# A change to a kernel

A Trainium2 kernel in Tile for eight cores. Each change is traced through the code before it is run; then its result is given, and at the end why.

## The inputs

From the reference program:

~~~python
D_MODEL = 1024
BATCH = 1
SEQ = 1024
DEPTH = 1
GRID_W = 64
HEAD_DIM_A = 128
N_Q_HEADS_A = 8
N_KV_HEADS_A = 2
ROPE_THETA = 10000.0
Q_BLOCK = 128
HEAD_DIM_B = 64
N_HEADS_PER_DIL = 4
DIL_PAIRS = ((128, 1), (512, 4), (2048, 16))
N_HEADS_B = N_HEADS_PER_DIL * len(DIL_PAIRS)
BAND_BLOCK = 64
N_REL_BUCKETS = 32
REL_MAX_DIST = 1024
D_FF = 4 * D_MODEL
D_PLE = 256
NORM_EPS = 1e-6
NEG_INF = -1e30
SPLIT_SIZES = (
    N_Q_HEADS_A * HEAD_DIM_A,
    N_KV_HEADS_A * HEAD_DIM_A,
    N_KV_HEADS_A * HEAD_DIM_A,
    N_HEADS_B * HEAD_DIM_B,
    N_HEADS_B * HEAD_DIM_B,
    N_HEADS_B * HEAD_DIM_B,
    D_MODEL,
    D_MODEL,
)
D_IN_PROJ = sum(SPLIT_SIZES)
kernel_name = "hybrid_gqa_axialrope_dilated_swa_sqrelu_ple"
_drawn_inputs = setup_float32
def setup_float32(seed: int = 0) -> dict:
    key = jax.random.key(0)
    ks = jax.random.split(key, 20)
    f32 = jnp.float32
    def w(k, shape, fan_in):
        return jax.random.normal(k, shape, f32) * (fan_in ** -0.5)
    def gain(k, shape):
        return 1.0 + 0.05 * jax.random.normal(k, shape, f32)
    return {
        "x": jax.random.normal(ks[0], (BATCH, SEQ, D_MODEL), f32),
        "p": jax.random.normal(ks[1], (DEPTH, BATCH, SEQ, D_PLE), f32),
        "norm_mix_g": gain(ks[2], (DEPTH, D_MODEL)),
        "w_in": w(ks[3], (DEPTH, D_MODEL, D_IN_PROJ), D_MODEL),
        "b_gate": 0.02 * jax.random.normal(ks[4], (DEPTH, 2 * D_MODEL), f32),
        "q_norm_g": gain(ks[5], (DEPTH, HEAD_DIM_A)),
        "k_norm_g": gain(ks[6], (DEPTH, HEAD_DIM_A)),
        "rel_bias": 0.5 * jax.random.normal(ks[7], (N_REL_BUCKETS, N_HEADS_B), f32),
        "w_out_a": w(ks[8], (DEPTH, N_Q_HEADS_A * HEAD_DIM_A, D_MODEL), N_Q_HEADS_A * HEAD_DIM_A),
        "w_out_b": w(ks[9], (DEPTH, N_HEADS_PER_DIL * HEAD_DIM_B, D_MODEL), N_HEADS_PER_DIL * HEAD_DIM_B),
        "w_out": w(ks[10], (DEPTH, D_MODEL, D_MODEL), D_MODEL),
        "norm_mlp_g": gain(ks[11], (DEPTH, D_MODEL)),
        "w_ff1": w(ks[12], (DEPTH, D_MODEL, D_FF), D_MODEL),
        "w_ff2": w(ks[13], (DEPTH, D_FF, D_MODEL), D_FF),
        "norm_ple_g": gain(ks[14], (DEPTH, D_MODEL)),
        "w_ple_gate": w(ks[15], (DEPTH, D_MODEL, D_MODEL), D_MODEL),
        "w_ple": w(ks[16], (DEPTH, D_PLE, D_MODEL), D_PLE),
        "final_norm_g": gain(ks[17], (D_MODEL,)),
    }
def setup_float32(seed=0):
    import zlib
    import numpy as np
    out = dict(_drawn_inputs(seed))
    spreads = {}
    factors = {'norm_mix_g': 8.0,
     'b_gate': 8.0,
     'q_norm_g': 8.0,
     'k_norm_g': 8.0,
     'norm_ple_g': 200.0,
     'norm_mlp_g': 6.028,
     'p': 3.615,
     'w_ple_gate': 5.135,
     'w_ple': 3.623}
    for name, (base, spread) in spreads.items():
        noise = np.random.default_rng([zlib.crc32(name.encode()), seed]).standard_normal(out[name].shape)
        drawn = base * np.exp(spread * noise) if base else spread * noise
        out[name] = __import__('jax').numpy.asarray(drawn.astype(out[name].dtype))
    for name, factor in factors.items():
        out[name] = (out[name] * factor).astype(out[name].dtype)
    return out
def setup_inputs():
    return {k: jnp.asarray(v).astype(jnp.bfloat16) for k, v in setup_float32(0).items()}
~~~

## The kernel

This version passes the check below. Lines that stand in the diff are not repeated here, as marked.

~~~python
import math
# ... lines 2 to 7 stand in the diff
ACT = mybir.ActivationFunctionType
ALU = mybir.AluOpType
AX = mybir.AxisListType
EPS = 1e-6
NEG = -1e30
# ... lines 13 to 19 stand in the diff
    n = np.abs(rel)
    large = me + (np.log(np.maximum(n, 1) / me) / math.log(1024 / me) * (nb - me)).astype(np.int32)
    return ret + np.where(n < me, n, np.minimum(large, nb - 1)).astype(np.int32)
def _consts():
    inv = np.power(np.float32(10000.0), -np.arange(0, 64, 2, dtype=np.float32) / np.float32(64))
    rope = np.zeros((8, 128, 2, 128), np.float32)
    for c in range(8):
        r = 8 * np.arange(128) + RHO[c]
        for half, pos in ((0, r // 64), (1, r % 64)):
            ang = pos.astype(np.float32)[:, None] * inv[None, :]
            co, si = np.cos(ang), np.sin(ang)
            b = 64 * half
            rope[c, :, 0, b:b + 32] = co
            rope[c, :, 0, b + 32:b + 64] = co
            rope[c, :, 1, b:b + 32] = -si
            rope[c, :, 1, b + 32:b + 64] = si
    oh = np.zeros((33, 1408), np.float32)
    for v in range(640):
        o = v - 320
        oh[_bucket(np.array(o)) if abs(o) <= 64 else 32, v] = 1
    for v in range(512):
        o = v - 256
        oh[_bucket(np.array(o * 4)) if abs(o) <= 64 else 32, 640 + v] = 1
    for v in range(256):
        d = v - 128
        ok = d % 2 == 0 and abs(d // 2) <= 64
        oh[_bucket(np.array(d // 2 * 16)) if ok else 32, 1152 + v] = 1
    ident = np.concatenate([np.eye(128), np.eye(128)[::-1]], 1).astype(np.float32)
    b16 = ml_dtypes.bfloat16
    return rope.reshape(8, 128, 256), oh.astype(b16), np.ascontiguousarray(ident).astype(b16)
def kernel(tc, ins, outs):
    nc = tc.nc
    pe, dve, act, pool, sp = nc.tensor, nc.vector, nc.scalar, nc.gpsimd, nc.sync
    out = outs[0]
    rope_np, oh_np, id_np = _consts()
    rope_d = nc.inline_tensor(rope_np, name="rope_tab")
    oh_d = nc.inline_tensor(oh_np, name="onehot_tab")
    id_d = nc.inline_tensor(id_np, name="ident_tab")
    def sync_dep(frm, to):
# ... lines 59 to 68 stand in the diff
        cp = es.enter_context(tc.sbuf_pool(name="cst", bufs=1))
        wp = es.enter_context(tc.sbuf_pool(name="wts", bufs=10))
        tp2 = es.enter_context(tc.sbuf_pool(name="tmp2", bufs=2))
        dp = es.enter_context(tc.tile_pool(name="drm", bufs=1, space=bass.MemoryType.DRAM))
        pmm = es.enter_context(tc.psum_pool(name="pmm", bufs=2))
        pS = es.enter_context(tc.psum_pool(name="pS", bufs=2))
        ptp = es.enter_context(tc.psum_pool(name="ptp", bufs=2))
        def mmt(nm="mm"):
            return pmm.tile([128, 512], F32, name=nm, tag="mm")
        def St(nm="S"):
# ... lines 79 to 96 stand in the diff
        dve.tensor_copy(IH[:], ident[:, 0:128])
# ... lines 98 to 124 stand in the diff
            ms = cp.tile([128, w], F32, name=nm + "_ms")
            dve.tensor_scalar(ms[:], ss, 1.0 / n, EPS, ALU.mult, ALU.add)
# ... lines 127 to 147 stand in the diff
            pool.tensor_tensor(tabs[:, n, 0, :], rope[:, 0:128], qkg[:, n, :], ALU.mult)
            gv = qkg[:, n, :].rearrange("p (a b f) -> p a b f", a=2, b=2)
            tv = tabs[:, n, 1, :].rearrange("p (a b f) -> p a b f", a=2, b=2)
            rv = rope[:, 128:256].rearrange("p (a b f) -> p a b f", a=2, b=2)
            for b in range(2):
                pool.tensor_tensor(tv[:, :, b, :], rv[:, :, b, :], gv[:, :, 1 - b, :], ALU.mult)
            if sc != 1.0:
                pool.tensor_scalar(tabs[:, n], tabs[:, n], sc, None, ALU.mult)
        def rope_apply(ps, n, nh, dst, nm):
            a = tp2.tile([128, nh, 128], F32, name=nm + "_a", tag="ropea")
            b = tp2.tile([128, nh, 128], F32, name=nm + "_b", tag="ropeb")
            dve.tensor_tensor(a[:], ps, tabs[:, n, 0, :].unsqueeze(1).to_broadcast([128, nh, 128]), ALU.mult)
            pv = ps.rearrange("p h (a b f) -> p h a b f", a=2, b=2)
            bv = b[:].rearrange("p h (a b f) -> p h a b f", a=2, b=2)
            tv = tabs[:, n, 1, :].rearrange("p (a b f) -> p a b f", a=2, b=2)
            for s in range(2):
                dve.tensor_tensor(bv[:, :, :, s, :], pv[:, :, :, 1 - s, :], tv[:, :, s, :].unsqueeze(1).to_broadcast([128, nh, 2, 32]), ALU.mult)
            return a, b
        kv = mmt("kv")
        for k in range(8):
            pe.matmul(kv[:], lhsT=hT[:, k, :], rhs=w_kv[:, k, :], start=k == 0, stop=k == 7)
        mineA = cp.tile([128, 512], FH, name="mineA")
        ssk = cp.tile([128, 2], F32, name="ssk")
        for g in range(2):
            act.activation(junk[:, 0:128], kv[:, 128 * g:128 * g + 128], ACT.Square, accum_out=ssk[:, g:g + 1])
        act.activation(mineA[:, 256:512], kv[:, 256:512], ACT.Copy)
        rsk = rstd_of(ssk[:], 128, 2, "nk")
        ka, kb_ = rope_apply(kv[:, 0:256].rearrange("p (h d) -> p h d", h=2), 1, 2, None, "kr")
        dve.tensor_tensor(ka[:], ka[:], kb_[:], ALU.add)
        krot = cp.tile([128, 2, 128], FH, name="krot")
        dve.tensor_tensor(krot[:], ka[:], rsk[:].unsqueeze(2).to_broadcast([128, 2, 128]), ALU.mult)
        tk = tpt("tk")
# ... lines 180 to 190 stand in the diff
            for k in range(8):
                pe.matmul(q[:], lhsT=hT[:, k, :], rhs=wq[:, k, :], start=k == 0, stop=k == 7)
            for g in range(4):
                act.activation(junk[:, 0:128], q[:, 128 * g:128 * g + 128], ACT.Square, accum_out=ssq[:, 4 * half + g:4 * half + g + 1])
            qa, qb_ = rope_apply(q[:].rearrange("p (h d) -> p h d", h=4), 0, 4, None, "qr")
            qrot = tp2.tile([128, 4, 128], FH, name="qrot", tag="qrot")
            dve.tensor_tensor(qrot[:], qa[:], qb_[:], ALU.add)
            tq = tpt("tq")
            for g in range(4):
# ... lines 200 to 213 stand in the diff
        def projT(w, ncol, nm):
            ps = mmt(nm)
            for j in range(ncol // 128):
                for k in range(8):
# ... lines 218 to 242 stand in the diff
                m = min(512, n - s)
                bp = mmt("bp")
# ... lines 245 to 275 stand in the diff
            if scale is not None:
                nb = tp2.tile([128, 1], F32, name="negb", tag="negb")
                dve.tensor_tensor(nb[:], nm_[:], scale, ALU.mult)
            else:
                nb = nm_
            P = tp2.tile([128, 1024], FH, name="P", tag="P")
            l = tp2.tile([128, 1], F32, name="l", tag="l")
            act.activation(P[:, 0:w], S[:, 0:w], ACT.Exp, bias=nb[:], scale=scale if scale is not None else 1.0, accum_out=l[:])
            rl = tp2.tile([128, 1], F32, name="rl", tag="rl")
            dve.reciprocal(rl[:], l[:])
            Pn = tp2.tile([128, 1024], FH, name="Pn", tag="Pn")
            dve.tensor_scalar(Pn[:, 0:w], P[:, 0:w], rl[:, 0:1], None, ALU.mult)
            t = tpt("tP")
            for c in range(w // 128):
                pe.transpose(t[:, 128 * c:128 * c + 128], Pn[:, 128 * c:128 * c + 128], IH)
            PT = tp2.tile([128, 1024], FH, name="PT", tag="PT")
            hw = (w // 256) * 128
            dve.tensor_copy(PT[:, 0:hw], t[:, 0:hw])
            act.activation(PT[:, hw:w], t[:, hw:w], ACT.Copy)
            return PT
        oT = cp.tile([128, 8, 128], FH, name="oT")
        for hd in range(8):
            g = hd // 4
            S = St()
            for c in range(2):
                pe.matmul(S[:, 512 * c:512 * c + 512], lhsT=QT[:, hd, :], rhs=gA[:, 4 * c:4 * c + 4, 128 * g:128 * g + 128], start=True, stop=True)
            PT = softmax(S, 1024, rsq[:, hd:hd + 1], "A")
            o = mmt("o")
# ... lines 304 to 311 stand in the diff
                j, po = 2 * jj + hf, 64 * hf
# ... lines 313 to 348 stand in the diff
            for j in range(4):
                for k in range(8):
                    pe.matmul(ya[:, 128 * j:128 * j + 128], lhsT=woa[c][:, k, 128 * j:128 * j + 128], rhs=oT[:, k, :], start=k == 0, stop=k == 7)
            m1 = tp2.tile([128, 512], F32, name="m1", tag="ropea")
            dve.scalar_tensor_tensor(m1[:], tg[:, 4 * c:4 * c + 4, :].rearrange("p a r -> p (a r)"), 1.0, ya[:], ALU.add, ALU.mult)
            yb = mmt("yb")
            for j in range(4):
                for k in range(2):
                    n0 = 512 * c + 128 * j
                    pe.matmul(yb[:, 128 * j:128 * j + 128], lhsT=wob[:, k, n0:n0 + 128], rhs=oTB[:, k, :], start=k == 0, stop=k == 1)
# ... lines 359 to 448 stand in the diff
            sp.dma_start(out=ov[:, b], in_=al[:, :, b, :])
~~~

## The check

Each version is built for the chip and then run in the instruction-level simulator with its race detector on. The run must end, and the outputs must be finite and agree with the reference within bounds. A version can fail by a data race, a semaphore race, a deadlock, NaN or inf, wrong values, a read of memory that it has not written, or a refusal by the build. The simulator fills memory that was never written with NaN and refuses most reads of bytes that still belong to an earlier tile. Tile gives a tile its slot at its first write; tiles of one tag take their slots in the order in which the code first writes them, while other ready work may be reordered; a deadlock over slots is found when the kernel is built. The race detector takes semaphore waits and drains, with what follows from them, as order. Queue order serves between TensorE's matmuls and transposes, except in the row-tile case below; on another engine it does not order a compute instruction's write after an earlier compute instruction's read, whatever the distance. It also counts as data races, when nothing orders them, two engines on one PSUM bank and 32-partition quadrant, reads included; two matmuls from different row tiles of one tiling mode into one bank and quadrant; and two Pool instructions in which different Q7 cores both read or both write the same 16 partitions, the cores being counted from each operand's start partition. A wait on an engine's compute instruction covers its earlier compute instructions. Most reads of SBUF or PSUM bytes last written under another tensor's name are refused, padding included.

## Change 1, to the kernel above

~~~diff
--- before.py
+++ after.py
@@ -2,6 +2,8 @@
 import numpy as np
 import ml_dtypes
 from concourse import mybir, bass
+from concourse.libnrt import TRN2_NUM_CORES_PER_NODE as NODE, PhysicalAddress, get_dma_mask_from_physical, logical_to_physical_core_id
+from concourse.kernels.custom_comms.operand import DstId, remote_transfer
 F32 = mybir.dt.float32
 BF = mybir.dt.bfloat16
 FH = mybir.dt.float16
@@ -13,7 +15,17 @@
 RHO = [4 * (c & 1) + (c >> 1) for c in range(8)]
 CORES = [list(range(8))]
 def input_shard_spec():
-    return {}
+    return {"w_ff1": (None, None, "hbm"), "w_ff2": (None, "hbm", None)}
+def _p2p(tc, cc, slot, dst, src, peer):
+    for arm in tc.SwitchCoreId([mybir.EngineType.Pool], n=2 * NODE):
+        lg = arm.logical % NODE
+        q = lg - lg % 8 + peer(lg % 8)
+        to = logical_to_physical_core_id(q, arm.node_id_4 & 1, trn_type="TRN2")
+        pa = PhysicalAddress.from_phys(to)
+        mask = get_dma_mask_from_physical(arm.pa.phys, to)
+        assert mask == 0xFFFF
+        cc.remote_dma_fused([remote_transfer(dst_ids=[DstId(rid=pa.rid, pnc=pa.pnc)], dma_engine_mask=mask, remote_sem=cc.sems[slot].sem, src=src, dst=dst)])
+    cc.wait_inc(cc.sems[slot], 16, acquire=[dst])
 def _bucket(rel):
     nb, me = 16, 8
     ret = (rel > 0).astype(np.int32) * nb
@@ -59,10 +71,7 @@
         tc.add_manual_dep(frm.ins, to.ins.name, mybir.DependencyInfo(mybir.DependencyClass.Sync, mybir.DependencyReason.DATA), reason="pace")
     spid = sp.partition_id()
     srho = sp.snap((spid % 2) * 4 + spid // 2, min_val=0, max_val=7)
-    apid = act.partition_id()
-    arho = act.snap((apid % 2) * 4 + apid // 2, min_val=0, max_val=7)
-    ar4 = act.snap(apid // 2, min_val=0, max_val=3)
-    ae = act.snap(apid % 2, min_val=0, max_val=1)
+    se = sp.snap(spid % 2, min_val=0, max_val=1)
     import contextlib
     es = contextlib.ExitStack()
     with es:
@@ -79,18 +88,47 @@
             return pS.tile([128, 1024], F32, name=nm, tag="S")
         def tpt(nm="tp", dt=FH):
             return ptp.tile([128, 1024], dt, name=nm, tag="tp")
-        def wload(src, a, b, nm):
+        hist = []
+        def wload(src, a, b, nm, after=None):
             t = wp.tile([128, 4096], BF, name=nm, tag="w")
             v = t[:, 0:a * b].rearrange("p (a b) -> p a b", a=a)
             d = sp.dma_start(out=v, in_=src)
+            if len(hist) >= 3:
+                sync_dep(hist[-3], d)
+            if after is not None:
+                sync_dep(after, d)
+            hist.append(d)
             return v, d
+        gA = cp.tile([128, 8, 512], FH, name="gA", tag="gAh")
+        gB_ = cp.tile([128, 4112], FH, name="gB", tag="gBx")
+        gB = gB_[:, 0:4096].rearrange("p (r f) -> p r f", r=8)
+        pool.memset(gB_[:, 4096:4112], 0.0)
+        rB1 = cp.tile([128, 512], FH, name="rB1")
+        rh2 = cp.tile([128, 8, 128], BF, name="rh2")
+        ry = cp.tile([128, 1024], F32, name="ry")
+        allo = cp.tile([128, 8, 1024], BF, name="allo")
+        cc = es.enter_context(tc.collective(replica_groups=CORES, shared_outs=[gA[:], gB, rB1[:], rh2[:], ry[:], allo[:]], sems=6))
         x_t = cp.tile([128, 1024], BF, name="x_t")
         xr = ins["x"][0].rearrange("(i r) d -> i r d", r=8)
         sp.dma_start(out=x_t[:].unsqueeze(1), in_=xr[:, bass.ds(srho, 1), :])
         w_in = ins["w_in"][0].rearrange("(p k) n -> p k n", k=8)
         w_kv, _ = wload(w_in[:, :, 1024:1536], 8, 512, "w_kv")
+        relb = cp.tile([33, 12], BF, name="relb")
+        pool.memset(relb[32:33, :], NEG)
+        sp.dma_start(out=relb[0:32, :], in_=ins["rel_bias"][:, :])
+        oh = cp.tile([33, 1408], BF, name="oh")
+        sp.dma_start(out=oh[:], in_=oh_d[:, :])
         w_q0, _ = wload(w_in[:, :, 0:512], 8, 512, "w_q0")
         w_q1, _ = wload(w_in[:, :, 512:1024], 8, 512, "w_q1")
+        w_kb0, _ = wload(w_in[:, :, 2304:2816], 8, 512, "w_kb0")
+        vrows = cp.tile([32, 128], BF, name="vrows")
+        sp.dma_start(out=vrows[0:16, :], in_=ins["b_gate"][0].rearrange("(j p) -> j p", p=128))
+        sp.dma_start(out=vrows[16:24, :], in_=ins["norm_mlp_g"][0].rearrange("(j p) -> j p", p=128))
+        sp.dma_start(out=vrows[24:32, :], in_=ins["norm_ple_g"][0].rearrange("(j p) -> j p", p=128))
+        p_t = cp.tile([128, 256], BF, name="p_t")
+        sp.dma_start(out=p_t[:].unsqueeze(1), in_=ins["p"][0, 0].rearrange("(i r) d -> i r d", r=8)[:, bass.ds(srho, 1), :])
+        fgb = cp.tile([128, 1024], BF, name="fgb")
+        sp.dma_start(out=fgb[:], in_=ins["final_norm_g"][:].unsqueeze(0).to_broadcast([128, 1024]))
         ident = cp.tile([128, 256], BF, name="ident")
         act.dma_start(out=ident[:], in_=id_d[:, :])
         IH = cp.tile([128, 128], FH, name="IH")
@@ -98,27 +136,12 @@
         IH = IH[:]
         I, J = ident[:, 0:128], ident[:, 128:256]
         rope = cp.tile([128, 256], F32, name="rope")
-        act.dma_start(out=rope[:].unsqueeze(1), in_=rope_d[:, :, :].rearrange("c i k -> i c k")[:, bass.ds(apid, 1), :])
+        sp.dma_start(out=rope[:].unsqueeze(1), in_=rope_d[:, :, :].rearrange("c i k -> i c k")[:, bass.ds(spid, 1), :])
         gmix = cp.tile([128, 8], BF, name="gmix")
         act.dma_start(out=gmix[:], in_=ins["norm_mix_g"][0].rearrange("(p k) -> p k", k=8))
         qkg = cp.tile([128, 2, 128], BF, name="qkg")
         act.dma_start(out=qkg[:, 0, :], in_=ins["q_norm_g"][0:1, :].partition_broadcast(128) if False else ins["q_norm_g"][0:1, :].to_broadcast([128, 128]))
         act.dma_start(out=qkg[:, 1, :], in_=ins["k_norm_g"][0:1, :].to_broadcast([128, 128]))
-        relb = cp.tile([33, 12], BF, name="relb")
-        pool.memset(relb[32:33, :], NEG)
-        act.dma_start(out=relb[0:32, :], in_=ins["rel_bias"][:, :])
-        oh = cp.tile([33, 1408], BF, name="oh")
-        act.dma_start(out=oh[:], in_=oh_d[:, :])
-        gmlp = cp.tile([128, 8], BF, name="gmlp")
-        act.dma_start(out=gmlp[:], in_=ins["norm_mlp_g"][0].rearrange("(p k) -> p k", k=8))
-        gple = cp.tile([128, 8], BF, name="gple")
-        act.dma_start(out=gple[:], in_=ins["norm_ple_g"][0].rearrange("(p k) -> p k", k=8))
-        bgr = cp.tile([16, 128], BF, name="bgr")
-        act.dma_start(out=bgr[:], in_=ins["b_gate"][0].rearrange("(j p) -> j p", p=128))
-        p_t = cp.tile([128, 256], BF, name="p_t")
-        act.dma_start(out=p_t[:].unsqueeze(1), in_=ins["p"][0, 0].rearrange("(i r) d -> i r d", r=8)[:, bass.ds(arho, 1), :])
-        fgb = cp.tile([128, 1024], BF, name="fgb")
-        act.dma_start(out=fgb[:], in_=ins["final_norm_g"][:].unsqueeze(0).to_broadcast([128, 1024]))
         mhalf = cp.tile([128, 8], F32, name="mhalf")
         pool.memset(mhalf[:], -0.5)
         def rstd_of(ss, n, w, nm):
@@ -127,21 +150,28 @@
             r = cp.tile([128, w], F32, name=nm + "_rs")
             pool.tensor_tensor(r[:], ms[:], mhalf[:, 0:w], ALU.pow)
             return r
-        def transpose_cols(src, g, nm, dt=BF):
-            t = tpt(nm + "_tp", dt)
-            sv = src.rearrange("r (p k) -> r p k", k=8)
-            for k in range(8):
-                pe.transpose(t[:, 128 * k:128 * k + 128], sv[:, :, k], I if dt is BF else IH)
-            o = cp.tile([128, 8, 128], dt, name=nm, tag="hTx")
-            dve.tensor_tensor(o[:], t[:].rearrange("p (k r) -> p k r", k=8), g.unsqueeze(2).to_broadcast([128, 8, 128]), ALU.mult)
-            return o
-        junk = cp.tile([128, 1024], F32, name="junk")
+        def rstd_parts(parts, nm):
+            ms = cp.tile([128, 1], F32, name=nm + "_ms")
+            dve.scalar_tensor_tensor(ms[:], parts[:, 0:1], EPS, parts[:, 1:2], ALU.add, ALU.add)
+            r = cp.tile([128, 1], F32, name=nm + "_rs")
+            pool.tensor_tensor(r[:], ms[:], mhalf[:, 0:1], ALU.pow)
+            return r
+        def transpose_half(o, src, g, half, nm, dt, perm):
+            t = ptp.tile([128, 512], dt, name=nm + "_tp", tag="tp")
+            for k in range(4):
+                kk = 4 * half + k
+                col = src.rearrange("r (p k) -> r p k", k=8)[:, :, kk] if perm else src[:, 128 * kk:128 * kk + 128]
+                pe.transpose(t[:, 128 * k:128 * k + 128], col, I if dt is BF else IH)
+            dve.tensor_tensor(o[:, 4 * half:4 * half + 4, :], t[:].rearrange("p (k r) -> p k r", k=4), g[:, 4 * half:4 * half + 4].unsqueeze(2).to_broadcast([128, 4, 128]), ALU.mult)
+        junk = cp.tile([128, 1024], BF, name="junk")
         ss0 = cp.tile([128, 1], F32, name="ss0")
         act.activation(junk[:], x_t[:], ACT.Square, accum_out=ss0[:])
         rs0 = rstd_of(ss0[:], 1024, 1, "n0")
         h = cp.tile([128, 1024], FH, name="h", tag="hb")
         dve.tensor_scalar(h[:], x_t[:], rs0[:, 0:1], None, ALU.mult)
-        hT = transpose_cols(h[:], gmix[:], "hT", FH)
+        hT = cp.tile([128, 8, 128], FH, name="hT")
+        for half in range(2):
+            transpose_half(hT, h[:], gmix[:], half, "hT", FH, True)
         tabs = cp.tile([128, 2, 2, 128], F32, name="tabs")
         qs = 128.0 ** -0.5
         for n, sc in ((1, 1.0), (0, qs)):
@@ -180,11 +210,9 @@
         for g in range(2):
             pe.transpose(tk[:, 128 * g:128 * g + 128], krot[:, g, :], IH)
         evk = dve.tensor_copy(mineA[:, 0:256], tk[:, 0:256])
-        gA = cp.tile([128, 8, 512], FH, name="gA", tag="gAh")
-        with tc.collective(replica_groups=CORES, shared_outs=[gA[:]], sems=1) as cc:
-            inc = cc.remote_dma_broadcast_einops(gA[:], mineA[:], remote_sem=cc.sems[0], repeat="R p f -> S p R f")
-            cc.wait_inc(cc.sems[0], inc, acquire=[gA[:]])
-        QT = cp.tile([128, 8, 128], FH, name="QT")
+        inc = cc.remote_dma_broadcast_einops(gA[:], mineA[:], remote_sem=cc.sems[0], repeat="R p f -> S p R f")
+        cc.wait_inc(cc.sems[0], inc, acquire=[gA[:]])
+        QT = cp.tile([128, 8, 128], FH, name="QT", tag="QTx")
         ssq = cp.tile([128, 8], F32, name="ssq")
         for half, wq in enumerate((w_q0, w_q1)):
             q = mmt("q")
@@ -200,14 +228,13 @@
                 pe.transpose(tq[:, 128 * g:128 * g + 128], qrot[:, g, :], IH)
             act.activation(QT[:, 4 * half:4 * half + 4, :], tq[:, 0:512].rearrange("p (h r) -> p h r", h=4), ACT.Copy)
         rsq = rstd_of(ssq[:], 128, 8, "nq")
-        w_kb0, d0 = wload(w_in[:, :, 2304:2816], 8, 512, "w_kb0")
-        sync_dep(d0, evk)
+        w_vb0, _ = wload(w_in[:, :, 3072:3584], 8, 512, "w_vb0", after=evk)
         w_kb1, _ = wload(w_in[:, :, 2816:3072], 8, 256, "w_kb1")
-        w_vb0, _ = wload(w_in[:, :, 3072:3584], 8, 512, "w_vb0")
         w_vb1, _ = wload(w_in[:, :, 3584:3840], 8, 256, "w_vb1")
         w_qb0, _ = wload(w_in[:, :, 1536:2048], 8, 512, "w_qb0")
         w_qb1, _ = wload(w_in[:, :, 2048:2304], 8, 256, "w_qb1")
-        mineB = cp.tile([128, 1024], FH, name="mineB")
+        mineB = cp.tile([128, 512], FH, name="mineB")
+        mineB1 = cp.tile([128, 512], FH, name="mineB1")
         kT2 = cp.tile([128, 2, 128], FH, name="kT2")
         v2 = cp.tile([128, 256], FH, name="v2")
         QTB = cp.tile([128, 6, 128], FH, name="QTB")
@@ -218,25 +245,15 @@
                     pe.matmul(ps[:, 128 * j:128 * j + 128], lhsT=w[:, k, 128 * j:128 * j + 128], rhs=hT[:, k, :], start=k == 0, stop=k == 7)
             return ps
         ps = projT(w_kb0, 512, "kb0")
-        act.activation(mineB[:, 512:1024], ps[:], ACT.Copy)
-        ps = projT(w_kb1, 256, "kb1")
-        act.activation(kT2[:], ps[:, 0:256].rearrange("p (a r) -> p a r", a=2), ACT.Copy)
+        act.activation(mineB[:, 256:512], ps[:, 0:256], ACT.Copy)
+        dve.tensor_copy(mineB1[:, 256:512], ps[:, 256:512])
         ps = mmt("vb0")
         for k in range(8):
             pe.matmul(ps[:], lhsT=hT[:, k, :], rhs=w_vb0[:, k, :], start=k == 0, stop=k == 7)
-        evb = act.activation(mineB[:, 0:512], ps[:], ACT.Copy)
-        ps = mmt("vb1")
-        for k in range(8):
-            pe.matmul(ps[:, 0:256], lhsT=hT[:, k, :], rhs=w_vb1[:, k, :], start=k == 0, stop=k == 7)
-        act.activation(v2[:], ps[:, 0:256], ACT.Copy)
-        gB = cp.tile([128, 8, 1024], FH, name="gB", tag="big")
-        with tc.collective(replica_groups=CORES, shared_outs=[gB[:]], sems=1) as cc:
-            inc = cc.remote_dma_broadcast_einops(gB[:], mineB[:], remote_sem=cc.sems[0], repeat="R p f -> S p R f")
-            cc.wait_inc(cc.sems[0], inc, acquire=[gB[:]])
-        ps = projT(w_qb0, 512, "qb0")
-        act.activation(QTB[:, 0:4, :], ps[:].rearrange("p (a r) -> p a r", a=4), ACT.Copy, scale=0.125)
-        ps = projT(w_qb1, 256, "qb1")
-        act.activation(QTB[:, 4:6, :], ps[:, 0:256].rearrange("p (a r) -> p a r", a=2), ACT.Copy, scale=0.125)
+        evb = act.activation(mineB[:, 0:256], ps[:, 0:256], ACT.Copy)
+        dve.tensor_copy(mineB1[:, 0:256], ps[:, 256:512])
+        inc = cc.remote_dma_broadcast_einops(gB, mineB[:], remote_sem=cc.sems[1], repeat="R p f -> S p R f")
+        cc.wait_inc(cc.sems[1], inc, acquire=[gB])
         vec = cp.tile([4, 1408], BF, name="vec")
         for grp, (o, n) in enumerate(((0, 640), (640, 512), (1152, 256))):
             for s in range(0, n, 512):
@@ -245,31 +262,51 @@
                 pe.matmul(bp[0:4, 0:m], lhsT=relb[:, 4 * grp:4 * grp + 4], rhs=oh[:, o + s:o + s + m], start=True, stop=True)
                 act.activation(vec[:, o + s:o + s + m], bp[0:4, 0:m], ACT.Copy)
         vd = dp.tile([4, 1408], BF, name="vd")
-        act.dma_start(out=vd[:, :], in_=vec[:])
-        bias02 = cp.tile([128, 4, 512], BF, name="bias02")
-        bias1 = cp.tile([128, 4, 256], BF, name="bias1")
+        sp.dma_start(out=vd[:, :], in_=vec[:])
+        ps = projT(w_kb1, 256, "kb1")
+        act.activation(kT2[:], ps[:, 0:256].rearrange("p (a r) -> p a r", a=2), ACT.Copy)
+        ps = mmt("vb1")
+        for k in range(8):
+            pe.matmul(ps[:, 0:256], lhsT=hT[:, k, :], rhs=w_vb1[:, k, :], start=k == 0, stop=k == 7)
+        act.activation(v2[:], ps[:, 0:256], ACT.Copy)
+        ps = projT(w_qb0, 512, "qb0")
+        act.activation(QTB[:, 0:4, :], ps[:].rearrange("p (a r) -> p a r", a=4), ACT.Copy, scale=0.125)
+        ps = projT(w_qb1, 256, "qb1")
+        act.activation(QTB[:, 4:6, :], ps[:, 0:256].rearrange("p (a r) -> p a r", a=2), ACT.Copy, scale=0.125)
+        bias02 = cp.tile([128, 4, 512], BF, name="bias02", tag="b02")
+        bias1 = cp.tile([128, 2, 4, 256], BF, name="bias1", tag="b1x")
         vt, vo = vd[:, :].tensor, vd[:, :].offset
         for a in range(4):
-            act.dma_start(out=bias02[32 * a:32 * a + 32, :, 0:384], in_=bass.AP(vt, vo + 8 + 8 * 0 + (0) - arho, [[8, 32], [1408, 4], [1, 384]]))
-        act.dma_start(out=bias02[:, :, 384:512], in_=bass.AP(vt, vo + 1152 + 1, [[1, 128], [1408, 4], [1, 128]]))
-        act.dma_start(out=bias1[:], in_=bass.AP(vt, vo + 640 + 2 - ae, [[2, 128], [1408, 4], [1, 256]]))
+            sp.dma_start(out=bias02[32 * a:32 * a + 32, :, 0:384], in_=bass.AP(vt, vo + 8 - srho, [[8, 32], [1408, 4], [1, 384]]))
+        sp.dma_start(out=bias02[:, :, 384:512], in_=bass.AP(vt, vo + 1152 + 1, [[1, 128], [1408, 4], [1, 128]]))
+        sp.dma_start(out=bias1[:, 0], in_=bass.AP(vt, vo + 640 + 2, [[2, 128], [1408, 4], [1, 256]]))
+        sp.dma_start(out=bias1[:, 1], in_=bass.AP(vt, vo + 640 + 3 - 2 * se, [[2, 128], [1408, 4], [1, 256]]))
         pool.memset(bias02[96:128, :, 0:64], NEG)
         pool.memset(bias02[0:32, :, 320:384], NEG)
+        w_g = [wload(w_in[:, :, 3840 + 512 * c:4352 + 512 * c], 8, 512, f"w_g{c}", after=evb if c == 0 else None)[0] for c in range(2)]
         vdram = dp.tile([1152, 256], FH, name="vdram")
         zt = cp.tile([64, 256], FH, name="zt")
         pool.memset(zt[:], 0.0)
-        act.dma_start(out=vdram[0:64, :], in_=zt[:])
-        act.dma_start(out=vdram[1088:1152, :], in_=zt[:])
+        sp.dma_start(out=vdram[0:64, :], in_=zt[:])
+        sp.dma_start(out=vdram[1088:1152, :], in_=zt[:])
         vv = vdram[64:1088, :].rearrange("(i b a) d -> i b a d", b=2, a=4)
         for b in range(2):
-            act.dma_start(out=vv[:, b], in_=gB[:].rearrange("p (a b) f -> p a b f", b=2)[:, :, b, 0:256])
-        V0 = cp.tile([128, 9, 256], FH, name="V0")
-        act.dma_start(out=V0[:], in_=vdram[:, :].rearrange("(w p) d -> p w d", p=128))
-        K1 = cp.tile([128, 2, 256], FH, name="K1")
-        V1 = cp.tile([128, 2, 256], FH, name="V1")
-        gBp = gB[:].rearrange("p (a b) f -> p a b f", b=2)
-        act.dma_start(out=K1[:].unsqueeze(1), in_=gBp[:, bass.ds(ar4, 1), :, 768:1024])
-        act.dma_start(out=V1[:].unsqueeze(1), in_=gBp[:, bass.ds(ar4, 1), :, 256:512])
+            sp.dma_start(out=vv[:, b], in_=gB.rearrange("p (a b) f -> p a b f", b=2)[:, :, b, 0:256])
+        w_g.append(wload(w_in[:, :, 3840 + 1024:4352 + 1024], 8, 512, "w_g2")[0])
+        V0 = cp.tile([128, 9, 256], FH, name="V0", tag="V0x")
+        sp.dma_start(out=V0[:], in_=vdram[:, :].rearrange("(w p) d -> p w d", p=128))
+        w_g.append(wload(w_in[:, :, 3840 + 1536:4352 + 1536], 8, 512, "w_g3")[0])
+        bgp = tpt("bgp", BF)
+        pe.transpose(bgp[:, 0:32], vrows[:], ident[0:32, 0:32])
+        bg = cp.tile([128, 16], F32, name="bg")
+        dve.tensor_scalar(bg[:], bgp[:, 0:16], 0.5, None, ALU.mult)
+        gcol = cp.tile([128, 16], BF, name="gcol")
+        dve.tensor_copy(gcol[:], bgp[:, 16:32])
+        tg = cp.tile([128, 16, 128], FH, name="tg", tag="tgx")
+        def gate(c):
+            ps = projT(w_g[c], 512, "gt")
+            for j in range(4):
+                act.activation(tg[:, 4 * c + j, :], ps[:, 128 * j:128 * j + 128], ACT.Tanh, bias=bg[:, 4 * c + j:4 * c + j + 1], scale=0.5)
         def softmax(S, w, scale, nm):
             nm_ = tp2.tile([128, 1], F32, name="negm", tag="negm")
             dve.tensor_reduce(nm_[:], S[:, 0:w], axis=AX.X, op=ALU.max, negate=True)
@@ -304,8 +341,17 @@
             for R in range(8):
                 pe.matmul(o[:, 0:128], lhsT=gA[:, R, 256 + 128 * g:384 + 128 * g], rhs=PT[:, 128 * R:128 * R + 128], start=R == 0, stop=R == 7)
             dve.tensor_copy(oT[:, hd, :], o[:, 0:128])
+            if hd % 2 == 1:
+                gate(hd // 2)
+        _p2p(tc, cc, 2, rB1[:], mineB1[:], lambda r: r ^ 1)
+        w_oa = ins["w_out_a"][0].rearrange("(k p) n -> p k n", p=128)
+        w_ob = ins["w_out_b"][0].rearrange("(k p) n -> p k n", p=128)
+        woa = [wload(w_oa[:, :, 512 * c:512 * c + 512], 8, 512, f"w_oa{c}")[0] for c in range(2)]
+        wob, _ = wload(w_ob, 2, 1024, "w_ob")
+        w_o = ins["w_out"][0].rearrange("(k p) n -> p k n", p=128)
+        wo = [wload(w_o[:, :, 512 * c:512 * c + 512], 8, 512, f"w_o{c}")[0] for c in range(2)]
+        wpl, _ = wload(ins["w_ple"][0].rearrange("(p k) n -> p k n", k=2), 2, 1024, "w_pl")
         oTB = cp.tile([128, 2, 128], FH, name="oTB")
-        gBt, gBo = gB[:].tensor, gB[:].offset
         for jj in range(2):
             o = mmt("oB")
             for hf in range(2):
@@ -313,36 +359,23 @@
                 S = St()
                 ps_ = slice(po, po + 64)
                 pe.matmul(S[:, 0:512], lhsT=J, rhs=bias02[:, j, :], start=True, stop=False)
-                pe.matmul(S[:, 512:768], lhsT=J, rhs=bias1[:, j, :].rearrange("p (i h) -> p h i", h=2), start=True, stop=False)
+                pe.matmul(S[:, 512:768], lhsT=J, rhs=bias1[:, :, j, :].rearrange("p s (i h) -> p s i h", h=2)[:, :, :, 0], start=True, stop=False)
                 pe.matmul(S[:, 384:512], lhsT=QTB[ps_, 4 + jj, :], rhs=kT2[ps_, jj, :], start=False, stop=False)
-                pe.matmul(S[:, 512:768], lhsT=QTB[ps_, 2 + jj, :], rhs=K1[ps_, :, 128 * jj:128 * jj + 128], start=False, stop=True)
+                for hh, src in enumerate((mineB1, rB1)):
+                    pe.matmul(S[:, 512 + 128 * hh:640 + 128 * hh], lhsT=QTB[ps_, 2 + jj, :], rhs=src[ps_, 256 + 128 * jj:384 + 128 * jj], start=False, stop=hh == 1)
                 for a in range(4):
-                    base = gB[ps_, 0, 512 + 128 * jj + 32 * a - 8:512 + 128 * jj + 32 * a - 7]
-                    rhs = bass.AP(base.tensor, base.offset, [list(base.ap[0]), [1, 48], [1024, 2], [2048, 4]])
+                    base = gB_[ps_, 256 + 128 * jj + 32 * a - 8:256 + 128 * jj + 32 * a - 7]
+                    rhs = bass.AP(base.tensor, base.offset, [list(base.ap[0]), [1, 48], [512, 2], [1024, 4]])
                     pe.matmul(S[32 * a:32 * a + 32, 0:384], lhsT=QTB[ps_, jj, 32 * a:32 * a + 32], rhs=rhs, start=False, stop=True)
                 PT = softmax(S, 768, None, "B")
                 hs = slice(64 * j, 64 * j + 64)
                 pe.matmul(o[ps_, 0:128], lhsT=v2[:, hs], rhs=PT[:, 384:512], start=True, stop=False)
                 for hh in range(2):
-                    pe.matmul(o[ps_, 0:128], lhsT=V1[:, hh, hs], rhs=PT[:, 512 + 128 * hh:640 + 128 * hh], start=False, stop=False)
+                    pe.matmul(o[ps_, 0:128], lhsT=(mineB1, rB1)[hh][:, hs], rhs=PT[:, 512 + 128 * hh:640 + 128 * hh], start=False, stop=False)
                 for a in range(4):
                     for u in range(3):
                         pe.matmul(o[ps_, 32 * a:32 * a + 32], lhsT=V0[:, 2 * a + u, hs], rhs=PT[:, 128 * u + 32 * a:128 * u + 32 * a + 32], start=False, stop=(a == 3 and u == 2))
             dve.tensor_copy(oTB[:, jj, :], o[:, 0:128])
-        bgp = tpt("bgp", BF)
-        pe.transpose(bgp[:, 0:16], bgr[:], ident[0:16, 0:16])
-        bg = cp.tile([128, 16], F32, name="bg")
-        dve.tensor_scalar(bg[:], bgp[:, 0:16], 0.5, None, ALU.mult)
-        tg = cp.tile([128, 16, 128], FH, name="tg")
-        for c in range(4):
-            wg, _ = wload(w_in[:, :, 3840 + 512 * c:4352 + 512 * c], 8, 512, f"w_g{c}")
-            ps = projT(wg, 512, "gt")
-            for j in range(4):
-                act.activation(tg[:, 4 * c + j, :], ps[:, 128 * j:128 * j + 128], ACT.Tanh, bias=bg[:, 4 * c + j:4 * c + j + 1], scale=0.5)
-        w_oa = ins["w_out_a"][0].rearrange("(k p) n -> p k n", p=128)
-        w_ob = ins["w_out_b"][0].rearrange("(k p) n -> p k n", p=128)
-        woa = [wload(w_oa[:, :, 512 * c:512 * c + 512], 8, 512, f"w_oa{c}")[0] for c in range(2)]
-        wob, _ = wload(w_ob, 2, 1024, "w_ob")
         mT = cp.tile([128, 8, 128], FH, name="mT")
         for c in range(2):
             ya = mmt("ya")
@@ -359,90 +392,98 @@
             m2 = tp2.tile([128, 512], F32, name="m2", tag="ropeb")
             dve.scalar_tensor_tensor(m2[:], tg[:, 8 + 4 * c:12 + 4 * c, :].rearrange("p a r -> p (a r)"), 1.0, yb[:], ALU.add, ALU.mult)
             dve.tensor_tensor(mT[:, 4 * c:4 * c + 4, :].rearrange("p a r -> p (a r)"), m1[:], m2[:], ALU.add)
-        w_o = ins["w_out"][0].rearrange("(k p) n -> p k n", p=128)
-        xm = cp.tile([128, 1024], F32, name="xm")
-        xmb = cp.tile([128, 1024], BF, name="xmb", tag="hb")
-        for c in range(2):
-            wo, _ = wload(w_o[:, :, 512 * c:512 * c + 512], 8, 512, f"w_o{c}")
-            ps = mmt("xo")
-            for k in range(8):
-                pe.matmul(ps[:], lhsT=mT[:, k, :], rhs=wo[:, k, :], start=k == 0, stop=k == 7)
-            cs = slice(512 * c, 512 * c + 512)
-            dve.scalar_tensor_tensor(xm[:, cs], ps[:], 0.5, x_t[:, cs], ALU.mult, ALU.add)
-            act.activation(xmb[:, cs], xm[:, cs], ACT.Copy)
-        ss1 = cp.tile([128, 1], F32, name="ss1")
-        act.activation(junk[:], xm[:], ACT.Square, accum_out=ss1[:])
-        rs1 = rstd_of(ss1[:], 1024, 1, "n1")
-        rs1q = cp.tile([128, 1], F32, name="rs1q")
-        dve.tensor_tensor(rs1q[:], rs1[:], rs1[:], ALU.mult)
-        h2T = transpose_cols(xmb[:], gmlp[:], "h2T")
-        w1 = ins["w_ff1"][0].rearrange("(p k) n -> p k n", k=8)
-        hid = cp.tile([128, 32, 128], BF, name="hid", tag="gAh")
-        for c in range(8):
-            wf, _ = wload(w1[:, :, 512 * c:512 * c + 512], 8, 512, f"w_f1{c}")
-            ps = mmt("f1")
-            for j in range(4):
-                for k in range(8):
-                    pe.matmul(ps[:, 128 * j:128 * j + 128], lhsT=wf[:, k, 128 * j:128 * j + 128], rhs=h2T[:, k, :], start=k == 0, stop=k == 7)
-            r = tp2.tile([128, 512], F32, name="relu", tag="relu")
-            act.activation(r[:], ps[:], ACT.Relu)
-            dve.scalar_tensor_tensor(hid[:, 4 * c:4 * c + 4, :].rearrange("p a r -> p (a r)"), ps[:], 0.0, r[:], ALU.max, ALU.mult)
-        w2 = ins["w_ff2"][0].rearrange("(f p) n -> p f n", p=128)
-        y = St("y")
-        for c in range(8):
-            wf, _ = wload(w2[:, 4 * c:4 * c + 4, :], 4, 1024, f"w_f2{c}")
-            for f in range(4):
-                for n in range(2):
-                    pe.matmul(y[:, 512 * n:512 * n + 512], lhsT=hid[:, 4 * c + f, :], rhs=wf[:, f, 512 * n:512 * n + 512], start=(c == 0 and f == 0), stop=(c == 7 and f == 3))
-        x3 = cp.tile([128, 1024], F32, name="x3")
-        x3b = cp.tile([128, 1024], BF, name="x3b", tag="hb")
-        for c in range(2):
-            cs = slice(512 * c, 512 * c + 512)
-            dve.scalar_tensor_tensor(x3[:, cs], y[:, cs], rs1q[:, 0:1], xm[:, cs], ALU.mult, ALU.add)
-            act.activation(x3b[:, cs], x3[:, cs], ACT.Copy)
-        ss2 = cp.tile([128, 1], F32, name="ss2")
-        act.activation(junk[:], x3[:], ACT.Square, accum_out=ss2[:])
-        rs2 = rstd_of(ss2[:], 1024, 1, "n2")
-        rs2h = cp.tile([128, 1], F32, name="rs2h")
-        dve.tensor_scalar(rs2h[:], rs2[:], 0.5, None, ALU.mult)
         tpp = tpt("tpp", BF)
         pv = p_t[:].rearrange("r (p k) -> r p k", k=2)
         for k in range(2):
             pe.transpose(tpp[:, 128 * k:128 * k + 128], pv[:, :, k], I)
         pT = cp.tile([128, 2, 128], BF, name="pT")
         dve.tensor_copy(pT[:], tpp[:, 0:256].rearrange("p (k r) -> p k r", k=2))
-        wpl, _ = wload(ins["w_ple"][0].rearrange("(p k) n -> p k n", k=2), 2, 1024, "w_pl")
-        plps = []
+        xm = cp.tile([128, 1024], F32, name="xm")
+        xmb = cp.tile([128, 1024], BF, name="xmb", tag="hb")
+        h2T = cp.tile([128, 8, 128], BF, name="h2T")
+        ss1 = cp.tile([128, 2], F32, name="ss1")
+        for c in range(2):
+            ps = mmt("xo")
+            for k in range(8):
+                pe.matmul(ps[:], lhsT=mT[:, k, :], rhs=wo[c][:, k, :], start=k == 0, stop=k == 7)
+            cs = slice(512 * c, 512 * c + 512)
+            dve.scalar_tensor_tensor(xm[:, cs], ps[:], 0.5, x_t[:, cs], ALU.mult, ALU.add)
+            act.activation(xmb[:, cs], xm[:, cs], ACT.Copy)
+            transpose_half(h2T, xmb[:], gcol[:, 0:8], c, "h2T", BF, False)
+        _p2p(tc, cc, 3, rh2[:], h2T[:], lambda r: r ^ 1)
+        for c in range(2):
+            act.activation(junk[:, 0:512], xm[:, 512 * c:512 * c + 512], ACT.Square, scale=1.0 / 32, accum_out=ss1[:, c:c + 1])
+        rs1 = rstd_parts(ss1, "n1")
+        rs1q = cp.tile([128, 1], F32, name="rs1q")
+        dve.tensor_tensor(rs1q[:], rs1[:], rs1[:], ALU.mult)
+        w1 = ins["w_ff1"][0].rearrange("(k p) n -> p k n", p=128)
+        w2 = ins["w_ff2"][0].rearrange("(f p) n -> p f n", p=128)
+        wf1 = [wload(w1[:, :, 512 * c:512 * c + 512], 8, 512, f"w_f1{c}")[0] for c in range(4)]
+        wf2 = [wload(w2[:, 4 * c:4 * c + 4, :], 4, 1024, f"w_f2{c}")[0] for c in range(4)]
+        wpg_v = ins["w_ple_gate"][0].rearrange("(k p) n -> p k n", p=128)
+        wpg = [wload(wpg_v[:, :, 512 * c:512 * c + 512], 8, 512, f"w_pg{c}")[0] for c in range(2)]
+        hid = cp.tile([128, 2, 16, 128], BF, name="hid", tag="gAh")
+        for who, c in ((0, 0), (0, 1), (1, 0), (1, 1), (0, 2), (1, 2), (0, 3), (1, 3)):
+            src = rh2 if who else h2T
+            ps = mmt("f1")
+            for j in range(4):
+                for k in range(8):
+                    pe.matmul(ps[:, 128 * j:128 * j + 128], lhsT=wf1[c][:, k, 128 * j:128 * j + 128], rhs=src[:, k, :], start=k == 0, stop=k == 7)
+            r = tp2.tile([128, 512], F32, name="relu", tag="ropea")
+            act.activation(r[:], ps[:], ACT.Relu)
+            dve.scalar_tensor_tensor(hid[:, who, 4 * c:4 * c + 4, :].rearrange("p a r -> p (a r)"), ps[:], 0.0, r[:], ALU.max, ALU.mult)
+        plh = cp.tile([128, 1024], F32, name="plh", tag="b1x")
         for c in range(2):
             ps = mmt("pl")
             for k in range(2):
                 pe.matmul(ps[:], lhsT=pT[:, k, :], rhs=wpl[:, k, 512 * c:512 * c + 512], start=k == 0, stop=k == 1)
-            pl = cp.tile([128, 512], F32, name=f"pl{c}")
-            dve.tensor_copy(pl[:], ps[:])
-            plps.append(pl)
-        h3T = transpose_cols(x3b[:], gple[:], "h3T")
-        wpg_v = ins["w_ple_gate"][0].rearrange("(p k) n -> p k n", k=8)
-        x4 = cp.tile([128, 1024], F32, name="x4")
+            act.activation(plh[:, 512 * c:512 * c + 512], ps[:], ACT.Copy, scale=0.5)
+        yp = St("yp")
+        for f in range(16):
+            for n in range(2):
+                pe.matmul(yp[:, 512 * n:512 * n + 512], lhsT=hid[:, 1, f, :], rhs=wf2[f // 4][:, f % 4, 512 * n:512 * n + 512], start=f == 0, stop=f == 15)
+        ysend = cp.tile([128, 1024], F32, name="ysend", tag="gBx")
+        dve.tensor_copy(ysend[:, 0:512], yp[:, 0:512])
+        act.activation(ysend[:, 512:1024], yp[:, 512:1024], ACT.Copy)
+        _p2p(tc, cc, 4, ry[:], ysend[:], lambda r: r ^ 1)
+        xp = cp.tile([128, 1024], F32, name="xp", tag="V0x")
+        dve.scalar_tensor_tensor(xp[:], ry[:], rs1q[:, 0:1], xm[:], ALU.mult, ALU.add)
+        y = St("y")
+        x3 = cp.tile([128, 1024], F32, name="x3", tag="b02")
+        x3b = cp.tile([128, 1024], BF, name="x3b", tag="hb")
+        h3T = cp.tile([128, 8, 128], BF, name="h3T")
+        ss2 = cp.tile([128, 2], F32, name="ss2")
+        for n in range(2):
+            cs = slice(512 * n, 512 * n + 512)
+            for f in range(16):
+                pe.matmul(y[:, cs], lhsT=hid[:, 0, f, :], rhs=wf2[f // 4][:, f % 4, cs], start=f == 0, stop=f == 15)
+            dve.scalar_tensor_tensor(x3[:, cs], y[:, cs], rs1q[:, 0:1], xp[:, cs], ALU.mult, ALU.add)
+            act.activation(x3b[:, cs], x3[:, cs], ACT.Copy)
+            transpose_half(h3T, x3b[:], gcol[:, 8:16], n, "h3T", BF, False)
+            act.activation(junk[:, 0:512], x3[:, cs], ACT.Square, scale=1.0 / 32, accum_out=ss2[:, n:n + 1])
+        rs2 = rstd_parts(ss2, "n2")
+        rs2h = cp.tile([128, 1], F32, name="rs2h")
+        dve.tensor_scalar(rs2h[:], rs2[:], 0.5, None, ALU.mult)
+        x4 = cp.tile([128, 1024], F32, name="x4", tag="tgx")
+        ss3 = cp.tile([128, 2], F32, name="ss3")
+        pgs = [mmt("pg0"), mmt("pg1")]
+        for kk in range(2):
+            for c in range(2):
+                for k in range(4 * kk, 4 * kk + 4):
+                    pe.matmul(pgs[c][:], lhsT=h3T[:, k, :], rhs=wpg[c][:, k, :], start=k == 0, stop=k == 7)
         for c in range(2):
-            wpg, _ = wload(wpg_v[:, :, 512 * c:512 * c + 512], 8, 512, f"w_pg{c}")
             cs = slice(512 * c, 512 * c + 512)
-            ps = mmt("pg")
-            for k in range(8):
-                pe.matmul(ps[:], lhsT=h3T[:, k, :], rhs=wpg[:, k, :], start=k == 0, stop=k == 7)
             t = tp2.tile([128, 512], F32, name="tanh", tag="ropea")
-            act.activation(t[:], ps[:], ACT.Tanh, scale=rs2h[:, 0:1])
+            act.activation(t[:], pgs[c][:], ACT.Tanh, scale=rs2h[:, 0:1])
             gp = tp2.tile([128, 512], F32, name="gp", tag="ropeb")
-            dve.scalar_tensor_tensor(gp[:], t[:], 1.0, plps[c][:], ALU.add, ALU.mult)
-            dve.scalar_tensor_tensor(x4[:, cs], gp[:], 0.5, x3[:, cs], ALU.mult, ALU.add)
-        ss3 = cp.tile([128, 1], F32, name="ss3")
-        act.activation(junk[:], x4[:], ACT.Square, accum_out=ss3[:])
-        rs3 = rstd_of(ss3[:], 1024, 1, "n3")
-        ob = cp.tile([128, 1024], BF, name="ob")
+            dve.scalar_tensor_tensor(gp[:], t[:], 1.0, plh[:, cs], ALU.add, ALU.mult)
+            dve.tensor_tensor(x4[:, cs], gp[:], x3[:, cs], ALU.add)
+            act.activation(junk[:, 0:512], x4[:, cs], ACT.Square, scale=1.0 / 32, accum_out=ss3[:, c:c + 1])
+        rs3 = rstd_parts(ss3, "n3")
+        ob = cp.tile([128, 1024], BF, name="ob", tag="QTx")
         dve.scalar_tensor_tensor(ob[:], x4[:], rs3[:, 0:1], fgb[:], ALU.mult, ALU.mult)
-        allo = cp.tile([128, 8, 1024], BF, name="allo", tag="big")
-        with tc.collective(replica_groups=CORES, shared_outs=[allo[:]], sems=1) as cc:
-            inc = cc.remote_dma_broadcast_einops(allo[:], ob[:], remote_sem=cc.sems[0], repeat="R p f -> S p R f")
-            cc.wait_inc(cc.sems[0], inc, acquire=[allo[:]])
+        inc = cc.remote_dma_broadcast_einops(allo[:], ob[:], remote_sem=cc.sems[5], repeat="R p f -> S p R f")
+        cc.wait_inc(cc.sems[5], inc, acquire=[allo[:]])
         ov = out[0].rearrange("(i b a) d -> i b a d", b=2, a=4)
         al = allo[:].rearrange("p (a b) f -> p a b f", b=2)
         for b in range(2):
~~~

### Trace

1. Diff order. Imports and `_p2p`: a per-core send from Pool, waiting for 16 on one semaphore. Shard spec for `w_ff1`, `w_ff2`. ACT registers give way to `srho`, `se` on SP. `wload` gains pacing over `hist`. `gA`, `gB_` (4112 columns), `rB1`, `rh2`, `ry`, `allo` go under one collective with 6 semaphores. Small loads move to SP; `vrows` packs three vectors. `rstd_parts` and `transpose_half` are new; `junk` becomes BF. Part B splits into `mineB` (broadcast) and `mineB1` (pair exchange). `bias1` gets a pair axis. Gates move into the A loop. The MLP halves its weights per core and exchanges `rh2`, `ry`. Tags gAh, gBx, V0x, b02, b1x, tgx, QTx are shared. The tail uses `plh`, `pgs`, and semaphore 5.

2. Semaphores. Slots 0 and 1 serve the broadcasts, 2, 3, 4 the pair sends, 5 the output. Each is waited once. For slot 2, core r has one sender, r^1, with `assert mask == 0xFFFF`: 16 engines. The Trainium skill's DMA page says each participating engine posts +1 after its data, and only the full 16 means all landed. The wait is `cc.wait_inc(cc.sems[slot], 16, acquire=[dst])`. No second stream touches the same semaphore, so early completions cannot fill the count. The internals of `SwitchCoreId` and `remote_dma_fused` are not printed.

3. Can a remote write reach a destination in use? `rB1`, `rh2`, `ry`, `allo` are untagged, with no later tenant. `gA` shares gAh with `hid`, but `hid` follows the A loop, which read `gA` after the full wait, so all remote writes had landed. `ysend` takes gBx after the `gB_` readers. Sources `mineB1`, `h2T`, `ysend`, `ob` are never rewritten after being sent. No handshake is missing for buffers written only once remotely; entry to the single collective precedes them all. Whether its late close holds gAh is not shown by any printed line.

4. Does one core wait before it sends? Each `_p2p` sends first. Slot 2 needs `mineB1`, slot 3 `h2T`, slot 4 `yp`, which needs `rh2` from slot 3. The peer's slot 3 send depends on nothing from slot 4. The graph runs forward.

5. `gB_` bounds. Base column is 256+128jj+32a-8. For jj=0, a=0 it is 248; for jj=1, a=3 it is 472. The last element is 472+47+512+3*1024 = 4103, inside 4112. Columns 4096 to 4111 have `pool.memset(gB_[:, 4096:4112], 0.0)`, under the same tensor. Columns 248 to 255 and overruns into the next block are V values, finite, and the added bias there is NEG as before. Count 48*2*4 = 384 fits the output.

6. K and V layout. `kb0` columns 0:256 are the first two feature tiles, into `mineB[:, 256:512]`; 256:512 go to `mineB1[:, 256:512]`. The read `256 + 128 * jj` picks tile jj. V columns 0:256 feed `vdram`, 256:512 feed `mineB1[:, 0:256]`, read by `[:, hs]`. ACT and DVE read one PSUM bank of `ps`; Tile serializes same-bank pairs of engines within a tensor.

7. Is the peer right? RHO[c] = 4*(c&1)+(c>>1), so c^1 shifts the token residue by 4, the other half of dilation 4. Own offset: partition 127-q gives 640+2+254-2q+2i, relative 2(i-q). Peer with `3 - 2 * se` gives +1 for even, -1 for odd cores. Both match the token distances divided by 4. The largest address, 640+3+254+255 = 1152, is inside 1408, and belongs to an unused odd element.

8. PSUM groups. `S[:, 512:768]` opens with start=True over both halves, then each half is added with start=False; bits are set on those columns. Row tiles: one S uses only one 64-row half. `o` opens each half on its own quadrants, with a start per bank × quadrant. Banks total 2 + 2*2 + 2 = 8.

9. Weight slots, 10. Load 11 (`w_g1`) reuses `w_kv`; 14 (`w_oa0`) reuses `w_kb0`; 20 (`w_f10`) reuses `w_g0`, whose gate ran in the A loop. Pacing `hist[-3]` points backwards. No cycle.

10. Space. The cst tiles come to about 100,000 bytes, wts 81,920, tmp2 about 22,500: near 204,500 of about 212,992. Growth from `allo` is offset by the removed `big`, `K1`, `V1`, `relu`, and the halved `junk`. It fits with some 8 KiB left.

11. Vectors. `vrows` rows 0:16, 16:24, 24:32 are all written; the transpose takes 32 rows and `ident[0:32, 0:32]`. `gcol[p, k]` is gain 128k+p, matched by `src[:, 128 * kk:...]` and the `(k p)` weight views. `junk` as BF with an F32 `accum_out` has the form that `P` in FH with `l` already has.

12. MLP. Sixteen f tiles are 2048 rows, half of 4096, so the spec must split in two per HBM pair; the pair is r^1, as the Trainium skill puts NC0 and NC1 on one stack. `hid` is written for all eight (who, c). `yp` is the peer's rows; `ry` returns the own rows' other half; `xp` and `x3` scale both by `rs1q`. The sum is complete whichever half a core holds. Is "hbm" a two-way split? The spec's meaning is not printed, and nothing contradicts it.

13. Tail. Square with scale 1/32 gives x²/1024, and `rstd_parts` adds both parts with EPS. `y` is filled in bank halves, so DVE reads bank 0 while PE writes bank 1. `pgs` holds both mm slots with no third request in between. `plh` carries the 0.5 formerly in the `x4` line. The reused tags are fully rewritten: `xp` 4096 of 4608 bytes, `x3`, `x4`, `plh` 4096 each.

14. Weighing. No fault follows from the printed lines. The riskiest access is the peer's write into `rh2` and `ry`, closed by the wait for 16 with `acquire=[dst]` and by destinations of their own. Remaining doubt lies in the long-lived collective with reused gAh and gBx, and the shard spec. The forecast is a pass.

Verdict before the run: it passes the check (chance of passing: 73 in 100).

### Result

The version deadlocked.

~~~text
concourse.bass_interp.DeadlockException: Deadlock detected!
Core 0, ins I-129, InstDMACopy from kernel.py::95 deadlocked waiting for instruction I-140, InstDMACopy from kernel.py::95 to complete in instruction I-129
Core 0, ins I-136, InstDMACopy from kernel.py::95 deadlocked waiting for instruction I-283, InstDMACopy from kernel.py::95 to complete in instruction I-136
Core 0, ins I-193, InstMatmult from kernel.py::198 deadlocked waiting for instruction I-129, InstDMACopy from kernel.py::95 to complete in instruction I-193
Core 0, ins I-194, InstMatmult from kernel.py::198 deadlocked waiting for instruction I-129, InstDMACopy from kernel.py::95 to complete in instruction I-194
Core 0, ins I-194, InstMatmult from kernel.py::198 deadlocked waiting for instruction I-193, InstMatmult from kernels/tile_own
~~~

## Trying a fix

The message has one load of `wload`, I-129, waiting for a later one, I-140, and I-136 for I-283; the matmuls I-193 and I-194 wait on I-129; the last line is cut. The removed `sync_dep(d0, evk)` held load `d0` behind the copy `evk`, so the first argument waits for the second. The added `sync_dep(hist[-3], d)` has them swapped: the fourth load, `w_kb0`, makes `w_kv` wait for it, and the fifth, `w_vb0`, makes `w_q0` wait, which fits the pairs. The waiter stands earlier on SP's own queue, so neither load can start. `sync_dep(after, d)` has the same slip: `evk` and `evb` would wait for loads meant to follow them. The repair must make each new load the waiter. Swapping at both calls keeps `sync_dep` itself and the pacing.

~~~diff
--- before.py
+++ after.py
@@ -95,7 +95,7 @@
             d = sp.dma_start(out=v, in_=src)
             if len(hist) >= 3:
-                sync_dep(hist[-3], d)
+                sync_dep(d, hist[-3])
             if after is not None:
-                sync_dep(after, d)
+                sync_dep(d, after)
             hist.append(d)
             return v, d
~~~

Every pacing edge now runs from a load to one three places earlier, and `w_vb0` and `w_g0` wait for `evk` and `evb`, whose own loads SP has issued before them. No cycle remains in the printed order, and no space or slot count changes. The first fault stopped the run before the attention and the pair exchanges, so a second fault in the shard halves, the sends or the shared tags could still show. That risk is moderate. Chance of passing: 76 in 100.

The patched version passed the check.

The pass confirms the reversed arguments as the cause of the deadlock. It confirms neither of the two swapped calls alone, and the patched version was not run on a chip. The patch cures the fault: each wait now runs backwards in the code, as the change intended. It keeps the whole change, with the pacing and the two `after` waits in the direction that the change intended.

## Why change 1 failed

Two orders clash. Tile first writes the tiles of one tag in code order, so the `wload` copies, all of tag "w" and all issued from SP, stay in that order. The Trainium skill's DMA page, "DMA: Bandwidth & Descriptors", puts a copy's wait on the issuing sequencer, so a copy that waits for a later one of the same queue stops both. Before the change, `wload` added no edge, and the printed `sync_dep` call had the load first. Nothing here was seen on a chip.

The trace in hindsight. Step 9 failed: "Pacing `hist[-3]` points backwards. No cycle." It took the index as the direction of the wait and never asked which argument of `sync_dep` waits. The removed line `sync_dep(d0, evk)` has the load first and the eviction written before it second; the new calls put the load `d` second. The reversed edges need no reuse of slots to stop the run.

Step 8 is incomplete: "one S uses only one 64-row half" holds for the Q and K matmuls, but those with `lhsT=J` contract over all 128 partitions. The run of the patched version reported nothing there. The column range in step 5 and the largest bias address in step 7 recount correctly. Step 14's "No fault follows from the printed lines" falls with step 9. The doubts it kept, the long-lived collective and the shard spec, were not the cause, and the patched version passed with both unchanged.

To carry over. When a change adds manual dependencies between loads of one queue, establish from an existing call which argument waits, then check that no load waits, directly or through other instructions, for one that the queue issues after it.
